# Token-mixing phase: new issue order for every engine, with head norms, value scaling and the mix norm rebuilt on transposes and free-dim reductions

A Trainium2 kernel in Tile, reviewed for correctness before it was run.

## The reference

~~~python
import math
import jax, jax.numpy as jnp
from jax import lax
import numpy as np
D_MODEL = 1024
BATCH = 1
SEQ = 512
DEPTH = 1
MIX_WIDTH = D_MODEL
FNET_WIDTH = MIX_WIDTH // 2
FNET_GROUPS = 4
FNET_GROUP_DIM = FNET_WIDTH // FNET_GROUPS
HEAD_DIM = 64
N_Q_HEADS = (MIX_WIDTH - FNET_WIDTH) // HEAD_DIM
N_KV_HEADS = 2
GQA_GROUP = N_Q_HEADS // N_KV_HEADS
ATTN_WIDTH = N_Q_HEADS * HEAD_DIM
KV_WIDTH = N_KV_HEADS * HEAD_DIM
IN_WIDTH = FNET_WIDTH + ATTN_WIDTH + 2 * KV_WIDTH
D_FF = 2752
GRID_W = 64
AXIS_DIM = HEAD_DIM // 2
ROPE_THETA = 10000.0
Q_BLOCK = 128
EPS = 1e-6
kernel_name = "hybrid_fnet_gqa_axial_macaron_encoder"
def rms_norm(x, g):
    xf = x.astype(jnp.float32)
    y = xf * lax.rsqrt(jnp.mean(xf * xf, axis=-1, keepdims=True) + EPS)
    return (y * g.astype(jnp.float32)).astype(x.dtype)
def swiglu(h, w_gate, w_up, w_down):
    return (jax.nn.silu(h @ w_gate) * (h @ w_up)) @ w_down
def axial_rope_tables(seq):
    rows = seq // GRID_W
    row_idx = jnp.repeat(jnp.arange(rows, dtype=jnp.float32), GRID_W)
    col_idx = jnp.tile(jnp.arange(GRID_W, dtype=jnp.float32), rows)
    inv_freq = ROPE_THETA ** (-jnp.arange(0, AXIS_DIM, 2, dtype=jnp.float32) / AXIS_DIM)
    ang_r = row_idx[:, None] * inv_freq[None, :]
    ang_c = col_idx[:, None] * inv_freq[None, :]
    return jnp.cos(ang_r), jnp.sin(ang_r), jnp.cos(ang_c), jnp.sin(ang_c)
def rotate(x, cos, sin):
    half = x.shape[-1] // 2
    x1, x2 = x[..., :half], x[..., half:]
    c = cos[None, :, None, :].astype(x.dtype)
    s = sin[None, :, None, :].astype(x.dtype)
    return jnp.concatenate([x1 * c - x2 * s, x1 * s + x2 * c], axis=-1)
def apply_axial_rope(x, tables):
    cr, sr, cc, sc = tables
    return jnp.concatenate([rotate(x[..., :AXIS_DIM], cr, sr),
                            rotate(x[..., AXIS_DIM:], cc, sc)], axis=-1)
def fourier_mixer(hf, fnet_w, fnet_b):
    b, s, _ = hf.shape
    g = hf.reshape(b, s, FNET_GROUPS, FNET_GROUP_DIM).astype(jnp.float32)
    mixed = jnp.real(jnp.fft.fft2(g, axes=(1, 3), norm="ortho")).astype(hf.dtype)
    out = jnp.einsum('bsgc,gcd->bsgd', mixed, fnet_w) + fnet_b[None, None]
    return out.reshape(b, s, FNET_WIDTH)
def gqa_attention(q, k, v, q_norm, k_norm):
    b, s, _ = q.shape
    q = rms_norm(q.reshape(b, s, N_Q_HEADS, HEAD_DIM), q_norm)
    k = rms_norm(k.reshape(b, s, N_KV_HEADS, HEAD_DIM), k_norm)
    v = v.reshape(b, s, N_KV_HEADS, HEAD_DIM)
    tables = axial_rope_tables(s)
    q = apply_axial_rope(q, tables)
    k = apply_axial_rope(k, tables)
    scale = 1.0 / math.sqrt(HEAD_DIM)
    n_blocks = s // Q_BLOCK
    qb = q.reshape(b, n_blocks, Q_BLOCK, N_KV_HEADS, GQA_GROUP, HEAD_DIM)
    qb = jnp.moveaxis(qb, 1, 0)
    def attend_block(q_blk):
        scores = jnp.einsum('bqhgd,bkhd->bhgqk', q_blk, k).astype(jnp.float32) * scale
        p = jax.nn.softmax(scores, axis=-1).astype(v.dtype)
        return jnp.einsum('bhgqk,bkhd->bqhgd', p, v)
    o = lax.map(attend_block, qb)
    o = jnp.moveaxis(o, 0, 1)
    return o.reshape(b, s, ATTN_WIDTH)
def setup_inputs(seed: int = 0) -> dict:
    key = jax.random.key(seed)
    ks = jax.random.split(key, 20)
    D, F = D_MODEL, D_FF
    nrm = lambda k, shape, fan_in: jax.random.normal(k, shape, jnp.float32) * fan_in ** -0.5
    gain = lambda k, n: 1.0 + 0.05 * jax.random.normal(k, (n,), jnp.float32)
    return {
        "x": jax.random.normal(ks[0], (BATCH, SEQ, D), jnp.float32),
        "ffn1_norm": gain(ks[1], D),
        "ffn1_w_gate": nrm(ks[2], (D, F), D),
        "ffn1_w_up": nrm(ks[3], (D, F), D),
        "ffn1_w_down": nrm(ks[4], (F, D), F),
        "mix_norm": gain(ks[5], D),
        "w_in": nrm(ks[6], (D, IN_WIDTH), D),
        "fnet_w": nrm(ks[7], (FNET_GROUPS, FNET_GROUP_DIM, FNET_GROUP_DIM), FNET_GROUP_DIM),
        "fnet_b": 0.02 * jax.random.normal(ks[8], (FNET_GROUPS, FNET_GROUP_DIM), jnp.float32),
        "q_norm": gain(ks[9], HEAD_DIM),
        "k_norm": gain(ks[10], HEAD_DIM),
        "w_out": nrm(ks[11], (MIX_WIDTH, D), MIX_WIDTH),
        "ffn2_norm": gain(ks[12], D),
        "ffn2_w_gate": nrm(ks[13], (D, F), D),
        "ffn2_w_up": nrm(ks[14], (D, F), D),
        "ffn2_w_down": nrm(ks[15], (F, D), F),
        "final_norm": gain(ks[16], D),
    }
def reference(x, ffn1_norm, ffn1_w_gate, ffn1_w_up, ffn1_w_down, mix_norm, w_in,
              fnet_w, fnet_b, q_norm, k_norm, w_out, ffn2_norm, ffn2_w_gate,
              ffn2_w_up, ffn2_w_down, final_norm):
    for _ in range(DEPTH):
        x = x + 0.5 * swiglu(rms_norm(x, ffn1_norm), ffn1_w_gate, ffn1_w_up, ffn1_w_down)
        h = rms_norm(x, mix_norm)
        u = h @ w_in
        o0 = FNET_WIDTH
        o1 = o0 + ATTN_WIDTH
        o2 = o1 + KV_WIDTH
        f_out = fourier_mixer(u[..., :o0], fnet_w, fnet_b)
        a_out = gqa_attention(u[..., o0:o1], u[..., o1:o2], u[..., o2:], q_norm, k_norm)
        x = x + jnp.concatenate([f_out, a_out], axis=-1) @ w_out
        x = x + 0.5 * swiglu(rms_norm(x, ffn2_norm), ffn2_w_gate, ffn2_w_up, ffn2_w_down)
    return rms_norm(x, final_norm)
_drawn_inputs = setup_inputs
def setup_inputs(seed=0):
    import zlib
    import numpy as np
    out = dict(_drawn_inputs(seed))
    spreads = {}
    factors = {'fnet_b': 4.642, 'q_norm': 8.0, 'k_norm': 8.0, 'ffn2_norm': 3.19}
    for name, (base, spread) in spreads.items():
        noise = np.random.default_rng([zlib.crc32(name.encode()), seed]).standard_normal(out[name].shape)
        drawn = base * np.exp(spread * noise) if base else spread * noise
        out[name] = __import__('jax').numpy.asarray(drawn.astype(out[name].dtype))
    for name, factor in factors.items():
        out[name] = (out[name] * factor).astype(out[name].dtype)
    return out
~~~

## The kernel before

This version passed the check below.

Parts that the change does not touch are left out, as marked.

~~~python
import concourse.bass as bass
import concourse.tile as tile
from concourse import mybir
from concourse._compat import with_exitstack
from concourse.masks import make_identity
F32 = mybir.dt.float32
F32R = mybir.dt.float32r
BF16 = mybir.dt.bfloat16
AF = mybir.ActivationFunctionType
ALU = mybir.AluOpType
AX = mybir.AxisListType
P = 128
S = 512
D = 1024
KD = D // P
F = 2752
NF = F // P
FT = F - NF * P
NC = 2 * NF + 1
HD = 64
EPS = 1e-6
WARM = 9
FURTHER = 48
FURTHER_IN = "f0", "f1", "f2", "f3"
ROOM = 64
NS = 12
GROUPS1 = ((0, "t", 1, 2), range(3, 9), range(9, 15), range(15, 21))
GROUPS2 = ((0, "t", 1), range(2, 8), range(8, 14), range(14, 21))
PLACES = 7
HALF = S // 2
USES = "a11", "a12", "s1", "s2", "s4", "s3", "a22"
PIECES = (0, 2, 2, 0, 2, 1, 1)
KH = KD // 2
SKIP = 16
LAST = 3
CUT = 1, P // 2
HI_DVE = ("f0", "f1")
SWAP_DMA = ("q1", "q2", "q3")
ORDERED = {getattr(mybir.EngineType, e) for e in ("PE", "DVE", "Activation", "Pool", "SP")}
ORDER = """
wk.r wq0.r wv.r wk.h wk.l wq0.h k.0 cos k.1 wv.h wq1.r wq0.l k.2 k.3 wv.l wq2.r k.4 k.5 k.6 k.7 k.sw k.rc k.rs
q0.0 f0.r q0.1 q0.2 q0.3 k.sq n1.c n1.m wq1.h n1.p wq1.l q0.4 q0.5 q0.6 q0.7 wq2.h q0.rc v.0 wq3.r q0.sw wq2.l
q1.0 k.pq k.s0 f2.r q0.rs q0.ah v.1 v.2 v.3 q0.sq q0.bh k.s1 k.s2 kw q0.al v.4 v.5 v.6 kp km n1.t n1.b v.7
wq3.h q0.bl pos vt wq3.l k1.2 q0.pq q1.1 q1.2 q0.s0 k1.0 k1.1 k1.3 vp q1.3 q1.4 q1.5 q1.6 q1.7 k0.0 k0.2 v0.h
k0.1 f1.r k0.3 s001 s000 q0.s1 q1.sw q0.s2 v0.l f0.h q1.sd s002 s010 m001 q1.sq q1.pq s003 q2.0 q2.1 q2.2 q2.3
m002 m010 q1.s0 e010 q2.4 q2.5 e001 q2.6 f0.l v1.h q2.7 m003 m000 e002 e003 s011 e000 t000 t001 h001 q1.rc
q1.rs v1.l q3.0 q2.sw f1.h f1.l m011 l001 h000 l000 q2.sd q2.sq t002 s012 m012 h002 fw.r l002 q1.ah q1.al
q2.rc q3.1 q3.2 q3.3 q3.4 q3.5 q3.6 q3.7 q1.bh q1.bl e012 s100 e011 s102 q2.rs q3.sw q3.rc s013 m013 t003 f2.h
q2.bh q1.s1 q1.s2 v000 v001 f00.0 f2.l v002 q3.sq m100 q2.pq e013 q3.sd m102 h003 l003 t010 q2.ah q2.al e100
t013 e102 s101 m101 e101 f00.1 q2.bl f00.u t011 h011 v003 q2.s0 s103 t012 q3.rs q3.bh l011 f02.0 m103 s110
q3.pq h010 l010 v010 v011 o00.c o00.a s201 h012 l012 s111 e103 q3.s0 t100 q3.bl h013 l013 q3.ah t102 h100 m110
v012 v013 o01.c f3.r f02.1 h102 l100 s112 q3.s1 m111 e111 o01.a t101 s113 z0.r z0.w l102 f01.0 h101 e110 m112
z0.p l101 q2.s1 v100 e112 v101 m113 e113 s203 s200 t103 r0.m r0.h f02.e h103 f02.h z1.r q3.s2 q2.s2 m200 z1.w
e200 l103 r0.l t110 h110 t112 q3.al f01.1 v102 m203 v103 o10.c m201 f01.u l110 o0.r s202 m202 h112 f03.0 o10.a
f03.1 f3.h v110 f03.e t113 e201 t111 f03.h s210 f3.l f03.l f10.0 f10.1 o1.r l112 s211 h111 l111 v111 h113 v112
e203 f10.u l113 s212 m210 m211 e202 t200 m212 t202 s300 f02.l e210 t201 h202 l202 e211 v113 m300 h200 f12.0
h201 l200 l201 f12.1 fw.h fw.l s213 m213 e212 s301 t203 o11.c z1.p v200 v201 v202 o11.a r1.m f12.e e213 t210
s303 h203 l203 e300 t211 h210 f11.0 h211 r1.h m301 l210 l211 s302 f12.h t212 v203 e301 m303 o20.c f13.0 m302
r1.l e302 f12.l s311 f11.1 h212 o20.a m311 z2.r t213 v210 f13.1 l212 s310 o0.h o0.l o3.r map0 o2.r h213 f11.u
l213 e303 t300 t302 f13.e o1.h m310 o1.l v211 v212 v213 t301 f13.h e310 f13.l d00 o21.c o21.a d10 map1 h302
z2.w l302 z2.p map0.h map0.l t303 h300 e311 s312 map1.h l300 v300 r2.m d20 h303 o2.h m312 d01 map1.l s313 d11
h301 l303 l301 v301 m313 d0.h d0.l v302 v303 c0.s e312 e313 t312 t311 o2.l d1.h d1.l o30.c c0.q c0.c d21 h312
o30.a o6.r t310 h310 l312 h311 c1.c c0.o c0.h d31 l310 t313 z3.r z3.w d2.h o4.r l311 c1.s c1.q v310 d30 d3.h
v311 h313 v312 c0.l y0.0 y1.0 d2.l c2.s r2.h c2.c c1.o l313 y2.0 v313 c1.h d3.l z3.p c2.q c3.c c2.o c2.h c1.l
c3.s c2.l y1.1 c3.q y0.1 o31.c y2.1 y2.2 c3.o c3.h c3.l y1.2 y1.3 y0.2 y0.3 y2.3 y0.4 r2.l y0.5 y0.6 o31.a
r3.m r3.h r3.l y0.7 o3.h o3.l y2.4 y2.5 y2.6 y1.4 y1.5 y1.6 y1.7 y1.x o4.h y3.0 o5.r y3.1 o4.l y3.2 y3.3 y3.4
y3.5 y2.7 o5.h y3.6 y3.7 o6.h y2.x o7.r y0.x o6.l y0.q y4.0 y4.1 y4.2 y4.3 y4.4 o5.l y4.5 y4.6 y4.7 y2.q y1.q
y4.x y3.x y5.0 y5.1 y5.2 y3.h o7.h y1.h o7.l y1.l y1.a y2.a y5.3 y6.0 y0.h y5.4 y0.l y3.q y3.a y4.h y5.5 y5.6
y5.7 y5.x y6.1 y6.2 y6.3 y6.4 y6.5 y6.6 y4.q y5.q y4.a y5.h y6.7 y6.x y6.h y7.0 y7.1 y7.2 y7.3 y6.q y4.l y2.h
y7.4 y7.5 y7.6 y7.7 y5.l y3.l y2.l y5.a y6.a y6.l y7.x y7.q y7.h y7.l y7.a
"""
def asf(ap):
    return ap.bitcast(F32)
@with_exitstack
def encoder(ctx, tc, A, out):
    nc = tc.nc
    cp = ctx.enter_context(tc.tile_pool(name="const", bufs=1))
    wp = ctx.enter_context(tc.tile_pool(name="weights", bufs=3))
    ring = cp.tile([P, NS * KD * P + 2 * ROOM], F32R, name="ring")
    taken = []
    def room(pool, n):
        pool.tile([P, n // 4], F32, name=f"room{len(rooms)}")
        rooms.append(n)
    rooms = []
    room(cp, 192)
    tp = ctx.enter_context(tc.tile_pool(name="temps", bufs=2))
    pp = ctx.enter_context(tc.tile_pool(name="psum", bufs=8, space=bass.MemoryType.PSUM))
    def bank(name):
        return pp.tile([P, S], F32, tag="bank", name=name)
    gx = cp.tile([P, 4 * KD + KD * S], F32, name="gx")
# ... lines 91 to 97 left out
    def run(steps):
        for _, f, a in steps:
            f(*a)
    def lows(lo, src, hi):
        nc.vector.tensor_tensor(out=lo, in0=src, in1=asf(hi), op=ALU.subtract)
    def slot_at(tile, i, rooms=0):
# ... lines 104 to 117 left out
    def raw_tile(src, name, n=KD):
        raw = wp.tile([P, KD, P], F32, tag="raw", name=f"raw_{name}")
        nc.sync.dma_start(out=raw[:, :n, :], in_=src)
        return raw
    def rest_by_dma(lo, hi, src):
        nc.scalar.activation(lo, asf(hi), AF.Copy, scale=-1.0)
        nc.gpsimd.dma_start(out=lo, in_=src, accum_op=ALU.add)
    def parts_of(n):
        return (slice(0, CUT[1]), slice(CUT[1], HALF)) if n == CUT[0] else (slice(0, HALF),)
    def weights(src, name, n=KD, raw=None, by_dma=False, skip=0):
        raw = raw or raw_tile(src, name, n)
        hi, lo = weight_slots(n, skip)
# ... lines 130 to 143 left out
    class Norm:
        def __init__(self, n):
            self.n = n
            self.acc = tp.tile([P, S], F32, tag="acc", name=f"acc{n}")
            self.r = cp.tile([P, 4], F32, name=f"r{n}")
            self.ms = cp.tile([P, 4], F32, name=f"ms{n}")
            self.rb = cp.tile([P, S], F32, tag="rb", bufs=2, name=f"rb{n}")
        def scale(self, k):
            self.scale_high(k)
            self.scale_low(k)
        def scale_high(self, k, by=None):
            g = gains[:, self.n, k : k + 1]
            if by:
# ... lines 157 to 164 left out
        def square(self, k, t=slice(0, S)):
            sq = self.acc if k == 0 else tp.tile([P, S], F32, tag="sq", name=f"sq{self.n}_{k}_{t.start}")
            nc.scalar.activation(sq[:, t], x[k][:, t], AF.Square)
            return sq
        def sums(self, k):
            sq = self.square(k)
            if k:
                nc.vector.tensor_tensor(out=self.acc, in0=self.acc, in1=sq, op=ALU.add)
        def add(self, k):
            self.scale(k)
            self.sums(k)
        def column(self, parts, c0=0, c1=4):
            ps = bank(f"ss{self.n}_{c0}")
            for c in range(c0, c1):
                self.sum(ps, c, parts)
            self.mean(ps, c0, c1)
            self.power(c0, c1)
        def sum(self, ps, c, parts, first=True, last=True, **how):
            for i, p in enumerate(parts):
                nc.tensor.matmul(
                    ps[:, 2 * c : 2 * c + 2], p[:, c * P : (c + 1) * P], ones,
                    start=first and i == 0, stop=last and i == len(parts) - 1, **how,
                )
        def mean(self, ps, c0, c1):
            cs = slice(c0, c1)
            nc.vector.tensor_scalar(
                out=self.ms[:, cs], in0=ps[:, 0:8].rearrange("p (c t) -> p c t", t=2)[:, cs, 0],
                scalar1=1.0 / D, scalar2=EPS, op0=ALU.mult, op1=ALU.add,
            )
        def power(self, c0, c1):
            cs = slice(c0, c1)
            nc.gpsimd.tensor_tensor(out=self.r[:, cs], in0=self.ms[:, cs], in1=mhalf[:, cs], op=ALU.pow)
        def turn(self, ps, c):
            r = self.r[:, c : c + 1].to_broadcast([P, P])
            nc.tensor.transpose(ps[:, c * P : (c + 1) * P], r, ident)
        def row(self, c0=0, c1=4):
            ps = bank(f"rp{self.n}_{c0}")
            for c in range(c0, c1):
# ... lines 203 to 205 left out
            return ps
        def rows(self, c0, c1):
            pss = [bank(f"rp{self.n}_{c0}{i}") for i in range(2)]
            for ps in pss:
# ... lines 210 to 214 left out
    def ffn(norm, after, wgu, wd, wdt, groups, opening, closing):
        n_ = norm.n
        n_plain = len(groups[0])
        with tc.tile_pool(name=f"act{n_}", bufs=1) as ap, tc.tile_pool(name=f"sums{n_}", bufs=2) as sp:
            room(ap, 192)
            at = ap.tile([P, PLACES, 2, S], F32R, name=f"at{n_}")
            room(ap, 192)
            rt = ap.tile([P, 7, 2, KH, HALF], F32R, name=f"rt{n_}")
# ... lines 223 to 239 left out
            def tail_weights():
                raw = wp.tile([P, D], F32, tag="raw", name=f"rawt{n_}")
# ... lines 242 to 246 left out
                for i in range(2):
                    c = slice(i * S, (i + 1) * S)
                    wt.append(tp.tile([P, S], F32R, tag="sq", name=f"wt{n_}_{i}"))
# ... lines 250 to 252 left out
            def operands(rp, i0, i1):
                for i in range(i0, i1):
                    b = sp.tile([P, 4, HALF], F32, tag="raw_g", name=f"b{n_}_{i}")
# ... lines 256 to 261 left out
                    t = sp.tile([P, 4, HALF], F32, tag=("s12", "s34")[i % 2], bufs=1, name=f"t{n_}_{i}")
# ... lines 263 to 280 left out
            def prepare(j):
                g = sp.tile([P, KD * P], F32, tag="raw_g", name=f"raw_g{n_}_{j}")
                u = wp.tile([P, KD * P], F32, tag="raw", name=f"raw_u{n_}_{j}")
# ... lines 284 to 286 left out
                s12 = sp.tile([P, 2 * S], F32, tag="s12", bufs=1, name=f"s12_{n_}_{j}")
                s34 = sp.tile([P, 2 * S], F32, tag="s34", bufs=1, name=f"s34_{n_}_{j}")
# ... lines 289 to 315 left out
            def seven(js, done):
# ... lines 317 to 330 left out
                def kept(ps, n, j):
                    t = sp.tile([P, HALF], F32, tag=n, name=f"{n}{n_}_{j}")
                    nc.scalar.copy(t, ps)
                    return t
                def step(j, w, n):
# ... lines 336 to 340 left out
                    elif n == 1:
                        ps = bank(f"p2{n_}_{j}")[:, :HALF]
                        multiply(ps, "a12", "b21", w, True)
                        b["g"] = tp.tile([P, S], F32, tag="g", name=f"g{n_}_{j}")
# ... lines 345 to 356 left out
                    elif n == 6:
                        multiply(b["r"], "s3", "t3", w, False)
                        b["u"] = tp.tile([P, S], F32, tag="u", name=f"u{n_}_{j}")
# ... lines 360 to 430 left out
            def finished(c):
                return sp.tile([P, D], F32, tag="raw_g", name=f"y{c}")
# ... lines 433 to 506 left out
    def evacuate(at, n_, pss, norm):
        g = tp.tile([P, S], F32, tag="g", name=f"g{n_}p")
        u = tp.tile([P, S], F32, tag="u", name=f"u{n_}p")
# ... lines 510 to 526 left out
    raws = [wp.tile([P, 2, 4, P], F32, tag="raw", name=f"raw_first{i}") for i in range(KH)]
# ... lines 528 to 533 left out
    ones = cp.tile([P, 2], F32, name="ones")
    nc.vector.memset(ones, 1.0)
    nc.scalar.activation(cp.tile([P, 2], F32, name="table"), ones, AF.Silu)
# ... lines 537 to 547 left out
    ident = cp.tile([P, P], F32, name="ident")
    make_identity(nc, ident)
    halves = cp.tile([P, 2], F32, name="halves")
# ... lines 551 to 553 left out
    mhalf = cp.tile([P, 8], F32, name="mhalf")
    nc.vector.memset(mhalf, -0.5)
    qkg = cp.tile([P, 2], F32, name="qkg")
    fb = cp.tile([P, 4], F32, name="fb")
    def opening1(gate, column, row):
# ... lines 559 to 565 left out
        def weight_lows(i, k):
            hi, lo = ws[i]
            lows(lo[:, k % 2], raws[i][:, k % 2], hi[:, k % 2])
        def products(k):
            hi, lo = ws[k // 2]
            passes = [(c, w, m) for w, m in ((hi, hh), (hi, hl), (lo, hh)) for c in range(4)]
            for n, (c, w, m) in enumerate(passes):
                if (k, n) == (6, 8):
                    sums()
                if (k, n) == (7, 4):
                    row()
                nc.tensor.matmul(
                    pss[c], w[:, k % 2, c], m[k], start=k == 0 and m is hh and w is hi,
                    stop=k == KD - 1 and w is lo,
                )
        ss = []
        def sums():
            ss.append(bank("ss0"))
            for c in range(4):
                n0.sum(ss[0], c, [n0.acc])
        with tc.manual_schedule(engines={mybir.EngineType.Activation, mybir.EngineType.DVE}):
            for k in range(KD):
# ... lines 588 to 598 left out
            n0.scale_low(KD - 1)
            n0.mean(ss[0], 0, 4)
            n0.power(0, 4)
            weight_lows(KH - 1, KD - 1)
# ... lines 603 to 606 left out
    with in_order():
        ffn(n0, n1, A["wgu1"], A["wd1"], A["wdt1"], GROUPS1, opening1, None)
    n2 = Norm(2)
    with tc.tile_pool(name="mix", bufs=1) as mp, tc.tile_pool(name="mixt", bufs=1) as mt:
        room(mp, 192)
        more_tile = mp.tile([P, 2 * KD * P + ROOM], F32R, name="more")
        more = [slot_at(more_tile, i) for i in range(2)]
        plain.extend(more)
        def temp(name):
            return mt.tile([P, S], F32, tag="t", bufs=9, name=name)
        cos = mp.tile([P, S], F32, name="cos")
        sin = mp.tile([P, S], F32, name="sin")
        chan = mp.tile([P, 4, P], F32R, name="chan")
        both = mp.tile([P, S], F32R, name="both")
        pos = mp.tile([P, 4 * 258 + 3 * 256], F32R, name="pos")
        room(mp, 32)
        coss = [[pos[:, (2 * p + i) * 258 : (2 * p + i + 1) * 258] for i in range(2)] for p in range(2)]
        sins = [[None, pos[:, 1032:1288]], [pos[:, 1288:1544], pos[:, 1544:1800]]]
        sc = mp.tile([P, 4, 10], F32, name="sc")
        room(mp, 32)
        ops = {}
        def op(name):
            def put(f):
                assert name not in ops, name
                ops[name] = f
                return f
            return put
        spare, held = [bank(f"mix{i}") for i in range(8)], {}
        def bank_for(name, readers=1):
            held[name] = [spare.pop(0), readers]
            return held[name][0]
        def read(name):
            held[name][1] -= 1
            if not held[name][1]:
                spare.append(held.pop(name)[0])
        raws, ws = {}, {}
        def weight_ops(name, src, n=KD):
# ... lines 644 to 655 left out
            def _():
                hi, lo = ws[name]
                lows(lo[:, :n, :], raws[name][:, :n, :], hi[:, :n, :])
        banks, rots, swaps, owns, sqs = {}, {}, {}, {}, {}
        def project_ops(c, name):
            weight_ops(f"w{name}", A["wins"][c])
            def step(k):
                if k == 0:
                    banks[name] = bank_for(name, {"v": 1, "k": 3, "q0": 3}.get(name, 2))
                whi, wlo = ws[f"w{name}"]
                product(banks[name], whi[:, k, :], wlo[:, k, :], hh[k], hl[k], k == 0, k == KD - 1)
            for k in range(KD):
                op(f"{name}.{k}")(lambda k=k: step(k))
        def rope_ops(name, g):
            by_dma = name in SWAP_DMA
            @op(f"{name}.sq")
            def _():
                sqs[name] = mt.tile([P, S], F32, tag="sqm", bufs=3, name=f"sq_{name}")
                nc.scalar.activation(sqs[name], banks[name], AF.Square)
                read(name)
            @op(f"{name}.sw")
            def _():
                swaps[name] = sw = tp.tile([P, S], F32, tag="g", name=f"sw_{name}")
                if by_dma:
                    owns[name] = mt.tile([P, S], F32, tag="own", name=f"own_{name}")
                    nc.scalar.activation(owns[name], banks[name], AF.Copy, scale=g)
                    read(name)
                    return
                for b in range(4):
                    o, i = b * 32, (b ^ 1) * 32
                    nc.scalar.activation(sw[o : o + 32], banks[name][i : i + 32], AF.Copy, scale=g[i : i + 32])
                read(name)
            if by_dma:
                @op(f"{name}.sd")
                def _():
                    for b in range(4):
                        o, i = b * 32, (b ^ 1) * 32
                        nc.sync.dma_start(out=swaps[name][o : o + 32], in_=owns[name][i : i + 32])
            @op(f"{name}.rc")
            def _():
                rots[name] = r = tp.tile([P, S], F32, tag="u", name=f"rot_{name}")
                if by_dma:
                    nc.vector.tensor_tensor(out=r, in0=owns[name], in1=cos, op=ALU.mult)
                else:
                    nc.vector.scalar_tensor_tensor(out=r, in0=banks[name], scalar=g, in1=cos, op0=ALU.mult, op1=ALU.mult)
                    read(name)
            @op(f"{name}.rs")
            def _():
                r, sw = rots[name], swaps[name]
                nc.vector.tensor_tensor(out=sw, in0=sw, in1=sin, op=ALU.mult)
                nc.vector.tensor_tensor(out=r, in0=r, in1=sw, op=ALU.add)
        def heads_ops(name, t, factor):
            v = sc[:, :, 2 * t : 2 * t + 2]
            rx = n1.r.unsqueeze(2).to_broadcast([P, 4, 2])
            @op(f"{name}.pq")
            def _():
                banks[f"pq{name}"] = pq = bank_for(f"pq{name}")
                for c in range(4):
                    nc.tensor.matmul(
                        pq[:, 2 * c : 2 * c + 2], sqs[name][:, c * P : (c + 1) * P], halves, start=True, stop=True
                    )
            @op(f"{name}.s0")
            def _():
                pq = banks[f"pq{name}"][:, 0:8].rearrange("p (c t) -> p c t", t=2)
                nc.vector.tensor_tensor(out=v, in0=pq, in1=rx, op=ALU.mult)
                read(f"pq{name}")
                nc.vector.tensor_tensor(out=v, in0=v, in1=rx, op=ALU.mult)
                nc.vector.tensor_scalar(out=v, in0=v, scalar1=1.0 / HD, scalar2=EPS, op0=ALU.mult, op1=ALU.add)
            @op(f"{name}.s1")
            def _():
                nc.gpsimd.tensor_tensor(out=v, in0=v, in1=mhalf.rearrange("p (c t) -> p c t", t=2), op=ALU.pow)
            @op(f"{name}.s2")
            def _():
                nc.vector.scalar_tensor_tensor(out=v, in0=v, scalar=factor, in1=rx, op0=ALU.mult, op1=ALU.mult)
        qa, qb = {}, {}
        def query_ops(t):
            name = f"q{t}"
            rope_ops(name, qkg[:, 0:1])
            @op(f"{name}.ah")
            def _():
                qa[t] = mp.tile([P, S], F32R, name=f"qa{t}")
                nc.scalar.copy(qa[t][0:HD], rots[name][0:HD])
            @op(f"{name}.al")
            def _():
                lows(qa[t][HD:P], rots[name][0:HD], qa[t][0:HD])
            @op(f"{name}.bh")
            def _():
                qb[t] = mp.tile([P, S], F32R, name=f"qb{t}")
                nc.scalar.copy(qb[t][HD:P], rots[name][HD:P])
            @op(f"{name}.bl")
            def _():
                lows(qb[t][0:HD], rots[name][HD:P], qb[t][HD:P])
        kw = tp.tile([P, 4, 2, HD], F32, tag="wide", bufs=1, name="kw")
        kst = [[mp.tile([P, S], F32R, name=f"ks{v}{o}") for o in range(2)] for v in range(2)]
        def key_ops():
            @op("kw")
            def _():
                nc.vector.tensor_copy(kw, sc[:, :, 0:2].unsqueeze(3).to_broadcast([P, 4, 2, HD]))
            @op("kp")
            def _():
                banks["kp"] = kp = bank_for("kp")
                for c in range(4):
                    nc.tensor.transpose(kp[:, c * P : (c + 1) * P], kw[:, c].rearrange("p a b -> p (a b)"), ident)
            @op("km")
            def _():
                nc.vector.tensor_tensor(out=rots["k"], in0=banks["kp"], in1=rots["k"], op=ALU.mult)
                read("kp")
            for v in range(2):
                own = slice(v * HD, (v + 1) * HD)
                oth = slice((1 - v) * HD, (2 - v) * HD)
                h1, h2 = kst[v]
                op(f"k{v}.0")(lambda own=own, h1=h1: nc.scalar.copy(h1[own], rots["k"][own]))
                op(f"k{v}.1")(lambda own=own, oth=oth, h1=h1: lows(h1[oth], rots["k"][own], h1[own]))
                op(f"k{v}.2")(lambda own=own, oth=oth, h2=h2: nc.scalar.copy(h2[oth], rots["k"][own]))
                op(f"k{v}.3")(lambda own=own, h1=h1, h2=h2: lows(h2[own], rots["k"][own], h1[own]))
        vst = mp.tile([P, 2, 4, 2, HD], F32R, name="vst")
        @op("vt")
        def _():
            rots["v"] = tp.tile([P, S], F32, tag="g", name="vt")
            nc.vector.tensor_tensor(out=rots["v"], in0=banks["v"], in1=n1.rb, op=ALU.mult)
            read("v")
        @op("vp")
        def _():
            banks["vp"] = vp = bank_for("vp", 2)
            for c in range(4):
                nc.tensor.transpose(vp[:, c * P : (c + 1) * P], rots["v"][:, c * P : (c + 1) * P], ident)
        def value_ops(v):
            def own():
                return banks["vp"].rearrange("p (c v e) -> p c v e", c=4, v=2)[:, :, v, :]
            op(f"v{v}.h")(lambda: nc.scalar.copy(vst[:, v, :, 0, :], own()))
            @op(f"v{v}.l")
            def _():
                lows(vst[:, v, :, 1, :], own(), vst[:, v, :, 0, :])
                read("vp")
        for v in range(2):
            value_ops(v)
        eh, el = ([[mp.tile([P, 2, 256], F32R, name=f"e{n}{h}{i}") for i in range(2)] for h in range(2)] for n in "hl")
        for i in range(4):
            weight_ops(f"f{i}", A["winf"][i].rearrange("p a (b c) -> p (a b) c", c=P))
        weight_ops("fw", A["fw"].rearrange("p (a b) -> p a b", b=P), 4)
        def fweights(i):
            return [w.rearrange("p (a b) c -> p a (b c)", a=4) for w in ws[f"f{i}"]]
        fes = {}
        def fproject_ops(h, c):
            cs = slice(c * P, (c + 1) * P)
            def half(i):
                if i == 0:
                    banks[f"f{h}{c}"] = bank_for(f"f{h}{c}")
                ps = banks[f"f{h}{c}"][:, 0:256]
                whi, wlo = fweights(2 * h + i)
                for a in range(4):
                    k = 4 * i + a
                    nc.tensor.matmul(ps, hh[k][:, cs], whi[:, a, :], start=k == 0, stop=False)
                    nc.tensor.matmul(ps, hl[k][:, cs], whi[:, a, :], start=False, stop=False)
                    nc.tensor.matmul(ps, hh[k][:, cs], wlo[:, a, :], start=False, stop=k == KD - 1)
            for i in range(2):
                op(f"f{h}{c}.{i}")(lambda i=i: half(i))
            r = n1.r[:, c : c + 1]
            if c < 2:
                @op(f"f{h}{c}.u")
                def _():
                    fes[h, c] = mt.tile([P, 256], F32, tag="fu", name=f"fu{h}{c}")
                    nc.scalar.activation(fes[h, c], banks[f"f{h}{c}"][:, 0:256], AF.Copy, scale=r)
                    read(f"f{h}{c}")
                return
            @op(f"f{h}{c}.e")
            def _():
                fes[h, c] = e = tp.tile([P, 2, 256], F32, tag="g", name=f"fe{h}{c}")
                for o, how in ((0, ALU.add), (1, ALU.subtract)):
                    nc.vector.scalar_tensor_tensor(
                        out=e[:, o], in0=banks[f"f{h}{c}"][:, 0:256], scalar=r, in1=fes[h, c - 2], op0=ALU.mult, op1=how
                    )
                read(f"f{h}{c}")
            op(f"f{h}{c}.h")(lambda: nc.scalar.copy(eh[h][c - 2], fes[h, c]))
            op(f"f{h}{c}.l")(lambda: lows(el[h][c - 2], fes[h, c], eh[h][c - 2]))
        mh, ml = ([e[g // 2][g % 2].rearrange("p a b -> p (a b)") for g in range(4)] for e in (eh, el))
        mapw = [(hh[0], hl[0]), (hh[1], hl[1])]
        def fold_ops(t):
            @op(f"map{t}")
            def _():
                banks[f"map{t}"] = bank_for(f"map{t}")
                whi, wlo = (w[:, :4, :].rearrange("p a b -> p (a b)") for w in ws["fw"])
                product(banks[f"map{t}"], chan[:, 2 * t, :], chan[:, 2 * t + 1, :], whi, wlo, True, True)
            op(f"map{t}.h")(lambda: nc.scalar.copy(mapw[t][0], banks[f"map{t}"]))
            @op(f"map{t}.l")
            def _():
                lows(mapw[t][1], banks[f"map{t}"], mapw[t][0])
                read(f"map{t}")
        def position_ops(g):
            gs = slice(g % 2 * P, (g % 2 + 1) * P)
            dh, dl = hh[2 + g % 2], hl[2 + g % 2]
            name = f"d{g}"
            def add(w, m, t):
                ps, first = banks[name], not started
                started.append(t)
                nc.tensor.matmul(
                    ps[:, t], w, m, start=first, stop=len(started) == 12, skip_group_check=True
                )
            started = []
# ... lines 855 to 875 left out
        def channel_ops(g):
# ... lines 877 to 887 left out
            def _():
                fos[g, 0] = mt.tile([P, 256], F32, tag="fq", name=f"fq{g}")
# ... lines 890 to 892 left out
            def _():
                q, pc = fos[g, 0], banks[f"pc{g}"]
                fos[g, 1] = o = tp.tile([P, S], F32, tag="g", name=f"fo{g}")
# ... lines 896 to 905 left out
        def score_ops(t, b, c):
# ... lines 907 to 915 left out
            def _():
                mxs[n] = mx = tp.tile([P, 1], F32, tag="mx", bufs=8, name=f"mx{n}")
# ... lines 918 to 920 left out
            def _():
                if t not in zs:
                    zs[t] = tp.tile([P, 4, 2], F32, tag="z", bufs=2, name=f"z{t}")
# ... lines 924 to 928 left out
        def turn_ops(t, b, kc):
# ... lines 930 to 936 left out
            def _():
                ph = mt.tile([P, S], F32R, tag="ph", bufs=3, name=f"ph{n}")
# ... lines 939 to 941 left out
            def _():
                pl = mt.tile([P, S], F32R, tag="pl", bufs=3, name=f"pl{n}")
# ... lines 944 to 946 left out
        def sum_ops(t):
# ... lines 948 to 951 left out
            def _():
                zw = tp.tile([P, 4, 2, HD], F32, tag="wide", bufs=1, name=f"zw{t}")
                nc.gpsimd.tensor_copy(zw, zs[t].unsqueeze(3).to_broadcast([P, 4, 2, HD]))
                zs[t] = zw
            @op(f"z{t}.p")
            def _():
                zps[t] = bank_for(f"z{t}")
                for c in range(4):
                    nc.tensor.transpose(zps[t][:, c * P : (c + 1) * P], zs[t][:, c].rearrange("p a b -> p (a b)"), ident)
        def attended_ops(t, b, kc):
            n = f"{t}{b}{kc}"
            @op(f"v{n}")
            def _():
                if kc == 0:
                    outs[t, b] = bank_for(f"o{t}{b}")
                w = vst[:, b, kc].rearrange("p a e -> p (a e)")
                for i, p in enumerate(parts[n]):
                    nc.tensor.matmul(outs[t, b], w, p, start=kc == 0 and i == 0, stop=kc == 3 and i == 1)
            if kc < 3:
                return
            own = slice(b * HD, (b + 1) * HD)
            @op(f"o{t}{b}.c")
            def _():
                if t not in pair:
                    pair[t] = tp.tile([P, S], F32, tag="u", name=f"oo{t}")
                nc.scalar.copy(pair[t][own], outs[t, b][HD:P])
            @op(f"o{t}{b}.a")
            def _():
                o = pair[t][own]
                nc.vector.tensor_tensor(out=o, in0=outs[t, b][0:HD], in1=o, op=ALU.add)
                read(f"o{t}{b}")
        def result_ops(t):
            @op(f"r{t}.m")
            def _():
                nc.vector.tensor_tensor(out=pair[t], in0=zps[t], in1=pair[t], op=ALU.mult)
                read(f"z{t}")
            op(f"r{t}.h")(lambda: nc.scalar.copy(qa[t], pair[t]))
            op(f"r{t}.l")(lambda: lows(qb[t], pair[t], qa[t]))
        def output_ops(d):
            weight_ops(f"o{d}", A["wo"][d])
            name = f"y{d}"
            def step(k):
                if k == 0:
                    banks[name] = bank_for(name)
                whi, wlo = ws[f"o{d}"]
                m = (mh[k], ml[k]) if k < 4 else (qa[k - 4], qb[k - 4])
                product(banks[name], whi[:, k, :], wlo[:, k, :], *m, k == 0, k == KD - 1)
            for k in range(KD):
                op(f"{name}.{k}")(lambda k=k: step(k))
            @op(f"{name}.x")
            def _():
                nc.vector.tensor_tensor(out=x[d], in0=banks[name], in1=x[d], op=ALU.add)
                read(name)
            op(f"{name}.h")(lambda: n2.scale_high(d))
            op(f"{name}.l")(lambda: n2.scale_low(d))
            @op(f"{name}.q")
            def _():
                sqs[name] = n2.square(d)
            if d:
                op(f"{name}.a")(lambda: nc.vector.tensor_tensor(out=n2.acc, in0=n2.acc, in1=sqs[name], op=ALU.add))
        scale = HD**-0.5
        for c, n in enumerate(("k", "q0", "q1", "q2", "q3", "v")):
            project_ops(c, n)
        rope_ops("k", qkg[:, 1:2])
        heads_ops("k", 0, 1.0)
        key_ops()
        for t in range(4):
            query_ops(t)
            heads_ops(f"q{t}", t + 1, scale)
            sum_ops(t)
            result_ops(t)
            fold_ops(t) if t < 2 else None
            channel_ops(t)
            position_ops(t)
            for b in range(2):
# ... lines 1027 to 1031 left out
        for d in range(KD):
            output_ops(d)
        @op("cos")
        def _():
            nc.sync.dma_start(out=cos, in_=A["cos"])
            nc.sync.dma_start(out=sin, in_=A["sin"])
        @op("n1.c")
        def _():
            banks["ss"] = bank_for("ss")
            for c in range(4):
                n1.sum(banks["ss"], c, [n1.acc])
        @op("n1.m")
        def _():
            n1.mean(banks["ss"], 0, 4)
            read("ss")
        op("n1.p")(lambda: n1.power(0, 4))
        @op("n1.t")
        def _():
            banks["rp"] = bank_for("rp")
            for c in range(4):
                n1.turn(banks["rp"], c)
        @op("n1.b")
        def _():
            nc.scalar.copy(n1.rb, banks["rp"])
            read("rp")
        @op("pos")
        def _():
            for t, n in ((chan, "chan"), (pos, "pos"), (both, "both")):
                nc.gpsimd.dma_start(out=t, in_=A[n])
        with tc.manual_schedule(engines=ORDERED):
            for name in ORDER.split():
# ... lines 1063 to 1068 left out
    def finish_half():
        t = slice(0, HALF)
        pr = n3.row(0, 2)
        for ks in (0, 1), (4, 5), (2, 3), (6, 7):
            if ks[0] in by_pool:
                for k in ks:
                    nc.gpsimd.tensor_tensor(out=x[k][:, t], in0=x[k][:, t], in1=n3.rb[:, t], op=ALU.mult)
                    nc.scalar.dma_start(out=first[:, k], in_=x[k][:, t])
            else:
                block = slice(ks[0], ks[-1] + 1)
                y = xt[:, block, t]
                nc.vector.tensor_tensor(out=y, in0=y, in1=pr[:, t].unsqueeze(1).to_broadcast(list(y.shape)), op=ALU.mult)
                nc.sync.dma_start(out=first[:, block], in_=y)
    def gained(k, t=slice(0, S)):
        nc.scalar.activation(x[k][:, t], x[k][:, t], AF.Copy, scale=gains[:, 3, k : k + 1])
    def closing(downs, residual, by_tokens, finished):
        n, fewer = LAST * P, KD - LAST
        gt = tp.tile([P, S], F32, tag="wide", bufs=1, name="gt")[:, :n]
# ... lines 1087 to 1090 left out
        for d, steps in downs:
# ... lines 1092 to 1094 left out
            residual(d, ps, t0)
            sq = n3.square(d, t0)
            nc.vector.tensor_tensor(out=n3.acc[:, t0], in0=n3.acc[:, t0], in1=sq[:, t0], op=ALU.add)
            gained(d, t0)
        turned = []
        squares = tp.tile([P, 4, 2], F32, tag="z", bufs=2, name="squares")[:, :, 0]
        def inverse(c, ps, z=None):
            sq = tp.tile([P, S], F32, tag="sq", name=f"sqt{c}")
            cs = slice(c, c + 1)
            nc.scalar.activation(sq[:, :n], ps[:, :n], AF.Square, scale=D**-0.5, accum_out=squares[:, cs])
            if c == 3:
                sums = bank("ss3_3")
                n3.sum(sums, c, [n3.acc])
                n3.mean(sums, c, c + 1)
                for a, b in (0, 3), (3, fewer):
                    pt = bank(f"xt{a}")
                    for k in range(a, b):
                        nc.tensor.transpose(pt[:, (k - a) * P : (k - a + 1) * P], x[k][:, c * P :], ident)
                    turned.append((a, pt[:, : (b - a) * P]))
            nc.vector.tensor_tensor(out=squares[:, cs], in0=squares[:, cs], in1=n3.ms[:, cs], op=ALU.add)
            nc.gpsimd.tensor_tensor(out=n3.r[:, cs], in0=squares[:, cs], in1=mhalf[:, cs], op=ALU.pow)
            if c == 3:
                nc.vector.tensor_tensor(out=z, in0=ps[:, :n], in1=gt, op=ALU.mult)
        def finish(c, ps):
            t = slice(c * P, (c + 1) * P)
# ... lines 1120 to 1137 left out
        z = tp.tile([P, S], F32, tag="u", name="z3")[:, :n]
# ... lines 1139 to 1235 left out
def kernel(**inputs):
# ... lines 1237 to 1242 left out
    aps = {
        n: nc.dram_tensor(f"in_{n}", a.shape, mybir.dt.from_np(a.dtype), kind="ExternalInput").ap()
        for n, a in arrays.items()
    }
    out = nc.dram_tensor("out_y", (2, P, KD * HALF), F32, kind="ExternalOutput").ap()
# ... lines 1248 to 1259 left out
~~~

## The change

The change re-plans the issue order of the whole mixing phase. It also shortens the norm chains. The row norm is folded into each head norm as an epsilon term `HD * EPS * ms`, so the two multiplies by `n1.r` and the `.s2` ops vanish. The squares are summed by PE transposes and a VectorE reduction. Values are scaled per token after their transpose, so the broadcast row `n1.rb` and its two ops are no longer needed.

~~~diff
--- before.py
+++ after.py
@@ -37,38 +37,38 @@
 HI_DVE = ("f0", "f1")
 SWAP_DMA = ("q1", "q2", "q3")
 ORDERED = {getattr(mybir.EngineType, e) for e in ("PE", "DVE", "Activation", "Pool", "SP")}
 ORDER = """
-wk.r wq0.r wv.r wk.h wk.l wq0.h k.0 cos k.1 wv.h wq1.r wq0.l k.2 k.3 wv.l wq2.r k.4 k.5 k.6 k.7 k.sw k.rc k.rs
-q0.0 f0.r q0.1 q0.2 q0.3 k.sq n1.c n1.m wq1.h n1.p wq1.l q0.4 q0.5 q0.6 q0.7 wq2.h q0.rc v.0 wq3.r q0.sw wq2.l
-q1.0 k.pq k.s0 f2.r q0.rs q0.ah v.1 v.2 v.3 q0.sq q0.bh k.s1 k.s2 kw q0.al v.4 v.5 v.6 kp km n1.t n1.b v.7
-wq3.h q0.bl pos vt wq3.l k1.2 q0.pq q1.1 q1.2 q0.s0 k1.0 k1.1 k1.3 vp q1.3 q1.4 q1.5 q1.6 q1.7 k0.0 k0.2 v0.h
-k0.1 f1.r k0.3 s001 s000 q0.s1 q1.sw q0.s2 v0.l f0.h q1.sd s002 s010 m001 q1.sq q1.pq s003 q2.0 q2.1 q2.2 q2.3
-m002 m010 q1.s0 e010 q2.4 q2.5 e001 q2.6 f0.l v1.h q2.7 m003 m000 e002 e003 s011 e000 t000 t001 h001 q1.rc
-q1.rs v1.l q3.0 q2.sw f1.h f1.l m011 l001 h000 l000 q2.sd q2.sq t002 s012 m012 h002 fw.r l002 q1.ah q1.al
-q2.rc q3.1 q3.2 q3.3 q3.4 q3.5 q3.6 q3.7 q1.bh q1.bl e012 s100 e011 s102 q2.rs q3.sw q3.rc s013 m013 t003 f2.h
-q2.bh q1.s1 q1.s2 v000 v001 f00.0 f2.l v002 q3.sq m100 q2.pq e013 q3.sd m102 h003 l003 t010 q2.ah q2.al e100
-t013 e102 s101 m101 e101 f00.1 q2.bl f00.u t011 h011 v003 q2.s0 s103 t012 q3.rs q3.bh l011 f02.0 m103 s110
-q3.pq h010 l010 v010 v011 o00.c o00.a s201 h012 l012 s111 e103 q3.s0 t100 q3.bl h013 l013 q3.ah t102 h100 m110
-v012 v013 o01.c f3.r f02.1 h102 l100 s112 q3.s1 m111 e111 o01.a t101 s113 z0.r z0.w l102 f01.0 h101 e110 m112
-z0.p l101 q2.s1 v100 e112 v101 m113 e113 s203 s200 t103 r0.m r0.h f02.e h103 f02.h z1.r q3.s2 q2.s2 m200 z1.w
-e200 l103 r0.l t110 h110 t112 q3.al f01.1 v102 m203 v103 o10.c m201 f01.u l110 o0.r s202 m202 h112 f03.0 o10.a
-f03.1 f3.h v110 f03.e t113 e201 t111 f03.h s210 f3.l f03.l f10.0 f10.1 o1.r l112 s211 h111 l111 v111 h113 v112
-e203 f10.u l113 s212 m210 m211 e202 t200 m212 t202 s300 f02.l e210 t201 h202 l202 e211 v113 m300 h200 f12.0
-h201 l200 l201 f12.1 fw.h fw.l s213 m213 e212 s301 t203 o11.c z1.p v200 v201 v202 o11.a r1.m f12.e e213 t210
-s303 h203 l203 e300 t211 h210 f11.0 h211 r1.h m301 l210 l211 s302 f12.h t212 v203 e301 m303 o20.c f13.0 m302
-r1.l e302 f12.l s311 f11.1 h212 o20.a m311 z2.r t213 v210 f13.1 l212 s310 o0.h o0.l o3.r map0 o2.r h213 f11.u
-l213 e303 t300 t302 f13.e o1.h m310 o1.l v211 v212 v213 t301 f13.h e310 f13.l d00 o21.c o21.a d10 map1 h302
-z2.w l302 z2.p map0.h map0.l t303 h300 e311 s312 map1.h l300 v300 r2.m d20 h303 o2.h m312 d01 map1.l s313 d11
-h301 l303 l301 v301 m313 d0.h d0.l v302 v303 c0.s e312 e313 t312 t311 o2.l d1.h d1.l o30.c c0.q c0.c d21 h312
-o30.a o6.r t310 h310 l312 h311 c1.c c0.o c0.h d31 l310 t313 z3.r z3.w d2.h o4.r l311 c1.s c1.q v310 d30 d3.h
-v311 h313 v312 c0.l y0.0 y1.0 d2.l c2.s r2.h c2.c c1.o l313 y2.0 v313 c1.h d3.l z3.p c2.q c3.c c2.o c2.h c1.l
-c3.s c2.l y1.1 c3.q y0.1 o31.c y2.1 y2.2 c3.o c3.h c3.l y1.2 y1.3 y0.2 y0.3 y2.3 y0.4 r2.l y0.5 y0.6 o31.a
-r3.m r3.h r3.l y0.7 o3.h o3.l y2.4 y2.5 y2.6 y1.4 y1.5 y1.6 y1.7 y1.x o4.h y3.0 o5.r y3.1 o4.l y3.2 y3.3 y3.4
-y3.5 y2.7 o5.h y3.6 y3.7 o6.h y2.x o7.r y0.x o6.l y0.q y4.0 y4.1 y4.2 y4.3 y4.4 o5.l y4.5 y4.6 y4.7 y2.q y1.q
-y4.x y3.x y5.0 y5.1 y5.2 y3.h o7.h y1.h o7.l y1.l y1.a y2.a y5.3 y6.0 y0.h y5.4 y0.l y3.q y3.a y4.h y5.5 y5.6
-y5.7 y5.x y6.1 y6.2 y6.3 y6.4 y6.5 y6.6 y4.q y5.q y4.a y5.h y6.7 y6.x y6.h y7.0 y7.1 y7.2 y7.3 y6.q y4.l y2.h
-y7.4 y7.5 y7.6 y7.7 y5.l y3.l y2.l y5.a y6.a y6.l y7.x y7.q y7.h y7.l y7.a
+wk.r wq0.r wk.h wq0.h wk.l k.0 wq1.r wq0.l k.1 k.2 k.3 q0.0 k.4 wv.r f3.r q0.1 k.5 k.6 k.7 q0.2 q0.3 wq1.h
+n1.c q0.4 k.sq q0.5 q0.6 k.pq wq3.r wv.h wq1.l cos q1.0 k.sw wv.l n1.m k.s0 q0.7 wq2.r q1.1 k.rc q0.sq q1.2
+q1.3 k.rs k.s1 wq2.h v.0 f0.r q1.4 q0.rc q0.sw kw v.1 v.2 kp wq2.l km q1.5 k1.0 q0.pq q1.6 q0.rs q1.7 q2.0
+q0.s0 k1.3 v.3 k1.2 k0.0 q1.sw k1.1 v.4 q0.ah q0.bh q1.sq k0.1 q2.1 k0.2 v.5 k0.3 q1.sd q0.s1 q2.2 q0.al q2.3
+q1.rc s003 wq3.h s002 q0.bl s001 s010 s000 q1.rs v.6 m003 e003 q2.4 v.7 s012 f1.r wq3.l q2.5 vt m002 m001
+q2.6 s013 f0.h q2.7 m000 q1.bh m013 f1.h e002 e000 f0.l f1.l q3.0 e001 e013 q3.1 q1.ah n1.p q3.2 q3.3 q2.sw
+t003 q1.pq vp h003 f00.0 q2.sq q3.4 q1.al q1.s0 m012 m010 t000 t001 q2.sd f00.1 vs q1.s1 s011 l003 e010 v.h
+h001 q3.5 h000 f2.r e012 q2.rc v.l m011 l000 q2.rs e011 f00.u s103 q3.6 q2.bh m103 l001 fw.r q3.7 f02.0 s102
+q1.bl q3.sw f2.h v000 m102 q2.bl f02.1 s110 q3.rc f01.0 q3.sq q3.sd f02.e f03.0 s113 t002 m110 e103 f01.1
+q3.rs f3.h m113 v001 h002 l002 e102 s111 e110 f3.l q3.pq e113 o0.r f01.u m111 f03.1 q2.ah q3.s0 t011 q2.pq
+t010 f03.e h011 s213 l011 v002 f03.h s101 q3.ah v003 f2.l q2.al e111 m101 z0.r q2.s0 h010 t013 f10.0 o00.c
+h013 f03.l l013 q2.s1 q3.bh e101 t012 f10.1 q3.al f10.u s100 f12.0 f12.1 pos m100 l010 m213 s112 v010 f02.h
+f13.0 q3.bl h012 o00.a m112 f11.0 f12.e q3.s1 e100 f02.l z0.w fw.h e213 l012 v011 t103 o0.h t100 e112 fw.l
+h103 s211 o0.l v012 f12.h t102 v013 m211 t101 l103 h100 o01.c f11.1 e211 h102 map0 l100 o01.a f12.l s203
+f11.u f13.1 v100 l102 m203 s212 map0.h h101 map0.l e203 f13.e z1.r m212 d00 f13.h s201 map1 map1.h e212 l101
+s202 d01 m201 d0.h m202 e201 map1.l d0.l v101 t110 v102 f13.l t111 s200 c0.s h110 l110 o1.r o2.r h111 c0.c
+c0.q v103 o3.r t112 o1.h s302 l111 c0.o t113 o10.c z1.w m200 h112 c0.h e200 m302 d20 e202 c0.l z0.p d21 v110
+v111 l112 r0.m d10 h113 l113 d2.h t200 e302 d11 v112 h200 d2.l s210 d1.h v113 o10.a l200 d1.l t202 t201 o11.c
+m210 h202 c1.s c1.q c1.c h201 o11.a l202 e210 v200 c1.o t203 h203 s311 l201 c2.c c2.s l203 t211 c2.q c2.o
+z1.p v201 c2.h t210 s310 m311 h210 r1.m v202 e311 s312 c2.l m312 v203 c1.h y0.0 d30 h211 d31 e312 s303 m310
+l210 s313 o4.r l211 m303 t213 v210 c1.l d3.h e310 h213 v211 d3.l t212 m313 y0.1 e303 c3.c h212 l212 r1.h s300
+y0.2 c3.s e313 l213 t311 m300 o6.r v212 o1.l t310 c3.q e300 t312 v213 y1.0 h310 z2.r y1.1 c3.o z2.w r0.h l310
+s301 h311 t313 c3.h r0.l h313 o20.c c3.l l311 o21.c y1.2 m301 e301 y0.3 r1.l l313 v310 y0.4 h312 z3.r y1.3
+t300 t301 v311 l312 o20.a o2.h o21.a t303 o2.l h300 y0.5 l300 h301 v312 y1.4 z2.p t302 h302 v313 l301 h303
+v300 z3.w z3.p r2.m v301 l302 o31.c r2.h y2.0 v302 l303 r2.l v303 o5.r o31.a y2.1 y1.5 o30.c o30.a r3.m r3.h
+y0.6 r3.l y1.6 y2.2 o7.r y2.3 y0.7 y0.x y1.7 o3.h y2.4 o4.h o3.l o4.l y2.5 y2.6 y2.7 o5.h y3.0 y0.h y3.1 y2.x
+y4.0 y0.l y2.h y1.x y2.l y3.2 y3.3 y3.4 y0.q y4.1 y4.2 o5.l y4.3 y4.4 y4.5 y4.6 y3.5 y5.0 y1.h y3.6 y3.7 y5.1
+y5.2 y3.x y4.7 y1.q o6.h y5.3 o6.l y3.h y2.q y4.x y3.q y5.4 y1.a y6.0 o7.h y6.1 y5.5 y6.2 o7.l y5.6 y6.3 y6.4
+y4.h y6.5 y6.6 y2.a y4.q y5.7 y3.a y1.l y5.x y7.0 y4.a y6.7 y4.l y5.h y6.x y7.1 y3.l y7.2 y7.3 y7.4 y7.5 y6.h
+y7.6 y6.l y5.q y5.a y6.q y7.7 y5.l y7.x y6.a y7.q y7.h y7.a y7.l
 """
 def asf(ap):
     return ap.bitcast(F32)
 @with_exitstack
@@ -622,9 +622,10 @@
         room(mp, 32)
         coss = [[pos[:, (2 * p + i) * 258 : (2 * p + i + 1) * 258] for i in range(2)] for p in range(2)]
         sins = [[None, pos[:, 1032:1288]], [pos[:, 1288:1544], pos[:, 1544:1800]]]
         sc = mp.tile([P, 4, 10], F32, name="sc")
-        room(mp, 32)
+        eps_ms = mp.tile([P, 4], F32, name="eps_ms")
+        room(mp, 16)
         ops = {}
         def op(name):
             def put(f):
                 assert name not in ops, name
@@ -703,31 +704,25 @@
             def _():
                 r, sw = rots[name], swaps[name]
                 nc.vector.tensor_tensor(out=sw, in0=sw, in1=sin, op=ALU.mult)
                 nc.vector.tensor_tensor(out=r, in0=r, in1=sw, op=ALU.add)
-        def heads_ops(name, t, factor):
+        def heads_ops(name, t):
             v = sc[:, :, 2 * t : 2 * t + 2]
-            rx = n1.r.unsqueeze(2).to_broadcast([P, 4, 2])
+            er = eps_ms.unsqueeze(2).to_broadcast([P, 4, 2])
             @op(f"{name}.pq")
             def _():
                 banks[f"pq{name}"] = pq = bank_for(f"pq{name}")
                 for c in range(4):
-                    nc.tensor.matmul(
-                        pq[:, 2 * c : 2 * c + 2], sqs[name][:, c * P : (c + 1) * P], halves, start=True, stop=True
-                    )
+                    nc.tensor.transpose(pq[:, c * P : (c + 1) * P], sqs[name][:, c * P : (c + 1) * P], ident)
             @op(f"{name}.s0")
             def _():
-                pq = banks[f"pq{name}"][:, 0:8].rearrange("p (c t) -> p c t", t=2)
-                nc.vector.tensor_tensor(out=v, in0=pq, in1=rx, op=ALU.mult)
+                pq = banks[f"pq{name}"].rearrange("p (c t e) -> p c t e", c=4, t=2)
+                nc.vector.tensor_reduce(out=v, in_=pq, axis=AX.X, op=ALU.add)
                 read(f"pq{name}")
-                nc.vector.tensor_tensor(out=v, in0=v, in1=rx, op=ALU.mult)
-                nc.vector.tensor_scalar(out=v, in0=v, scalar1=1.0 / HD, scalar2=EPS, op0=ALU.mult, op1=ALU.add)
+                nc.vector.tensor_tensor(out=v, in0=v, in1=er, op=ALU.add)
             @op(f"{name}.s1")
             def _():
                 nc.gpsimd.tensor_tensor(out=v, in0=v, in1=mhalf.rearrange("p (c t) -> p c t", t=2), op=ALU.pow)
-            @op(f"{name}.s2")
-            def _():
-                nc.vector.scalar_tensor_tensor(out=v, in0=v, scalar=factor, in1=rx, op0=ALU.mult, op1=ALU.mult)
         qa, qb = {}, {}
         def query_ops(t):
             name = f"q{t}"
             rope_ops(name, qkg[:, 0:1])
@@ -749,9 +744,12 @@
         kst = [[mp.tile([P, S], F32R, name=f"ks{v}{o}") for o in range(2)] for v in range(2)]
         def key_ops():
             @op("kw")
             def _():
-                nc.vector.tensor_copy(kw, sc[:, :, 0:2].unsqueeze(3).to_broadcast([P, 4, 2, HD]))
+                nc.vector.tensor_scalar(
+                    out=kw, in0=sc[:, :, 0:2].unsqueeze(3).to_broadcast([P, 4, 2, HD]),
+                    scalar1=HD**0.5, scalar2=None, op0=ALU.mult,
+                )
             @op("kp")
             def _():
                 banks["kp"] = kp = bank_for("kp")
                 for c in range(4):
@@ -771,25 +769,27 @@
         vst = mp.tile([P, 2, 4, 2, HD], F32R, name="vst")
         @op("vt")
         def _():
             rots["v"] = tp.tile([P, S], F32, tag="g", name="vt")
-            nc.vector.tensor_tensor(out=rots["v"], in0=banks["v"], in1=n1.rb, op=ALU.mult)
+            nc.scalar.copy(rots["v"], banks["v"])
             read("v")
         @op("vp")
         def _():
-            banks["vp"] = vp = bank_for("vp", 2)
+            banks["vp"] = vp = bank_for("vp")
             for c in range(4):
                 nc.tensor.transpose(vp[:, c * P : (c + 1) * P], rots["v"][:, c * P : (c + 1) * P], ident)
-        def value_ops(v):
-            def own():
-                return banks["vp"].rearrange("p (c v e) -> p c v e", c=4, v=2)[:, :, v, :]
-            op(f"v{v}.h")(lambda: nc.scalar.copy(vst[:, v, :, 0, :], own()))
-            @op(f"v{v}.l")
-            def _():
-                lows(vst[:, v, :, 1, :], own(), vst[:, v, :, 0, :])
-                read("vp")
-        for v in range(2):
-            value_ops(v)
+        @op("vs")
+        def _():
+            nc.vector.tensor_tensor(
+                out=rots["v"].rearrange("p (c e) -> p c e", c=4),
+                in0=banks["vp"].rearrange("p (c e) -> p c e", c=4),
+                in1=n1.r.unsqueeze(2).to_broadcast([P, 4, P]), op=ALU.mult,
+            )
+            read("vp")
+        def values():
+            return rots["v"].rearrange("p (c v e) -> p v c e", c=4, v=2)
+        op("v.h")(lambda: nc.scalar.copy(vst[:, :, :, 0, :], values()))
+        op("v.l")(lambda: lows(vst[:, :, :, 1, :], values(), vst[:, :, :, 0, :]))
         eh, el = ([[mp.tile([P, 2, 256], F32R, name=f"e{n}{h}{i}") for i in range(2)] for h in range(2)] for n in "hl")
         for i in range(4):
             weight_ops(f"f{i}", A["winf"][i].rearrange("p a (b c) -> p (a b) c", c=P))
         weight_ops("fw", A["fw"].rearrange("p (a b) -> p a b", b=P), 4)
@@ -1008,17 +1008,16 @@
             def _():
                 sqs[name] = n2.square(d)
             if d:
                 op(f"{name}.a")(lambda: nc.vector.tensor_tensor(out=n2.acc, in0=n2.acc, in1=sqs[name], op=ALU.add))
-        scale = HD**-0.5
         for c, n in enumerate(("k", "q0", "q1", "q2", "q3", "v")):
             project_ops(c, n)
         rope_ops("k", qkg[:, 1:2])
-        heads_ops("k", 0, 1.0)
+        heads_ops("k", 0)
         key_ops()
         for t in range(4):
             query_ops(t)
-            heads_ops(f"q{t}", t + 1, scale)
+            heads_ops(f"q{t}", t + 1)
             sum_ops(t)
             result_ops(t)
             fold_ops(t) if t < 2 else None
             channel_ops(t)
@@ -1036,25 +1035,18 @@
             nc.sync.dma_start(out=cos, in_=A["cos"])
             nc.sync.dma_start(out=sin, in_=A["sin"])
         @op("n1.c")
         def _():
-            banks["ss"] = bank_for("ss")
+            banks["ss"] = ss = bank_for("ss")
             for c in range(4):
-                n1.sum(banks["ss"], c, [n1.acc])
+                nc.tensor.transpose(ss[:, c * P : (c + 1) * P], n1.acc[:, c * P : (c + 1) * P], ident)
         @op("n1.m")
         def _():
-            n1.mean(banks["ss"], 0, 4)
+            nc.vector.tensor_reduce(out=n1.ms, in_=banks["ss"].rearrange("p (c e) -> p c e", c=4), axis=AX.X, op=ALU.add)
             read("ss")
+            nc.vector.tensor_scalar(out=n1.ms, in0=n1.ms, scalar1=1.0 / D, scalar2=EPS, op0=ALU.mult, op1=ALU.add)
+            nc.vector.tensor_scalar(out=eps_ms, in0=n1.ms, scalar1=HD * EPS, scalar2=None, op0=ALU.mult)
         op("n1.p")(lambda: n1.power(0, 4))
-        @op("n1.t")
-        def _():
-            banks["rp"] = bank_for("rp")
-            for c in range(4):
-                n1.turn(banks["rp"], c)
-        @op("n1.b")
-        def _():
-            nc.scalar.copy(n1.rb, banks["rp"])
-            read("rp")
         @op("pos")
         def _():
             for t, n in ((chan, "chan"), (pos, "pos"), (both, "both")):
                 nc.gpsimd.dma_start(out=t, in_=A[n])
~~~

## The check

The check is the build for the chip, then a run in the instruction-level simulator with its race detector on. The run must end, and the outputs must be finite and agree with the reference within bounds. The ways it can end:

A. it passes
B. a data race: two accesses to the same memory (SBUF, PSUM or DRAM) that nothing orders, a PSUM bank conflict among them
C. a semaphore race: a wait that different increments can meet, or an increment or clear that is not ordered with a wait and can change what the wait sees
D. deadlock or hang: instructions wait on each other for ever, whether the build finds the cycle, the simulator stops, or the run times out
E. NaN or inf turns up in an output or on the way
F. wrong values: finite, but they differ from the reference by more than the check allows
G. a read of memory that was never written or still holds another tile's data, or an access out of bounds
H. the build refuses the kernel: no space, an operand or instruction that the hardware rules do not allow, or a check of the builder such as low-precision accumulation
I. the chip stops the program with an error

## The review, before the run

**New arithmetic (safe).** With unscaled projections u and r = ms^-0.5, the normed head is u·8/sqrt(sum u² + 64·EPS·ms).
- `eps_ms` is `HD * EPS` times `n1.ms`, and ms already contains EPS.
- Keys get the 8 through `scalar1=HD**0.5`. For queries, 8 cancels the old `scale`, so dropping `.s2` is right.
- `n1.m` precedes `k.s0`. `n1.p` precedes `f00.u` and `vs`.

**Shapes (safe).**
- `pq` viewed as `p c t e` with e=64 reduces to [P,4,2], which matches `v`.
- `ss` reduces 128 columns per chunk into [P,4].
- `vs` multiplies token-major data by `n1.r[p,c]`. Its in-place write follows the transposes that read `rots["v"]`.
- `values()` is [P,2,4,64], like `vst[:, :, :, 0, :]`, with three free dims.

**PSUM banks (safe through the crowded stretch).** `spare` holds eight. Counting `bank_for` against `read`, the list reaches eight held at `f00.0`, `t001`, `s011`, `t002`, `f13.0`, `f11.0` and `t101`, never nine. From `d00` on it falls at times to two and reaches eight again, as at `v210`, but never nine.

**Weight slots (safe, assuming three hi/lo pairs in turn, since the slot code is not shown).** `wv.h` follows `k.7`, `wq2.h` follows `q0.7` and `f0.h` follows `v.7`. `f3.h` follows `f03.0`, `o0.h` follows `f11.0`, and `o3.h` follows `y0.7`.

**Tile slots.** Some first writes now stand before the release they need:
- `wq3.r` before `wq1.l`, and `o4.r` before `o1.l` (tag `raw`, three slots).
- `e101` before `t012` (tag `t`, nine slots).
- `z1.w` before `z0.p` (tag `wide`, one slot).
- `y3.q` before `y1.a` (tag `sq`, two slots).

In each case the releasing op is on another engine and needs nothing the blocked engine issues later. Per-engine order therefore makes progress. Tags `g`, `u`, `own`, `fu` and `z` are free in time.

**Space.** `eps_ms` plus a room of 16 replaces a room of 32. Padding of small tiles could add 32 bytes per partition, a small risk. `n1.rb` is never written now, and nothing visible reads it.

**Shared storage in the Fourier path (least trust).** `mh, ml` are not separate tiles. They are `e[g // 2][g % 2]` over `eh` and `el`, so `mh[0]` is all of `eh[0][0]` and `mh[2]` is all of `eh[1][0]`.

`position_ops(g)` picks 128 of 256 columns with `gs` from `g % 2`. Groups 0 and 1 must therefore both read `eh[0]`, and groups 2 and 3 both read `eh[1]`. Each needs both token blocks. The channel results must end in `mh[k]`/`ml[k]`, because `y{d}.{k}` multiplies those for k < 4. So `c0.h`/`c0.l` must come after `d00 d01 d10 d11`, and `c2.h`/`c2.l` after `d20 d21 d30 d31`.

The old order obeys this. `d11` is well before `c0.h`, and `d31 … d30 d3.h` come before `c2.h`.

The new order reads `h112 c0.h e200 m302 d20 e202 c0.l z0.p d21 v110 v111 l112 r0.m d10 … d11`. Group 1's position transform therefore starts after `eh[0][0]` and `el[0][0]` hold group 0's finished output. The same happens later: `c2.h … c2.l m312 v203 c1.h y0.0 d30 h211 d31`.

The writers of `mh` are in omitted lines, but no other mapping rescues it. When `c0.h` runs, only `d0` is complete and all four `eh` tiles still have readers.

Tile keeps the written order, so `d10` waits for `c0.h` and reads its result. That is a properly ordered read of initialised data: no race, no NaN, no stale-tile error. Half the token input of groups 1 and 3 is replaced by unrelated values of order one. This spreads through the position DFT and `w_out` into every output, far beyond rounding error.

**Chances:** A 9%, B 1%, C 1%, D 5%, E 1%, F 75%, G 2%, H 5%, I 1%.

Forecast: F

## The result

The version gave wrong values.

~~~text
output 0 (1, 512, 1024): relative error 2.878e-01 (under 2e-2 is asked for); farthest at (0, 388, 254): -2.205660104751587 for -0.737531304359436
~~~

## Why

**The fault is in `ORDER`: two Fourier groups are transformed over positions after part of their input has been overwritten.**

The storage is shared. `mh, ml` are built as `e[g // 2][g % 2]` over `eh` and `el`, so `mh[0]` is the whole of `eh[0][0]` and `mh[2]` is the whole of `eh[1][0]`. The tiles hold the folded projections first, written by `f{h}{c}.h` and `f{h}{c}.l`. Later they hold the Fourier results, which the output projection reads: `m = (mh[k], ml[k]) if k < 4 else (qa[k - 4], qb[k - 4])`.

Each of the two tiles of `eh[h]` holds two blocks of 256 columns and serves two groups. `position_ops(g)` picks its 128 with `gs = slice(g % 2 * P, (g % 2 + 1) * P)`. Groups 0 and 1 therefore read `eh[0]`, and groups 2 and 3 read `eh[1]`. A group's result may go into its `mh` tile only when both groups of that half have finished reading that tile.

The old order keeps this: `d00`, `d10`, `d01` and `d11` all precede `c0.h`, and `d20` to `d31` all precede `c2.h`. The new order does not:

- `c0.h e200 m302 d20 e202 c0.l z0.p d21 v110 v111 l112 r0.m d10`, with `d11` later still. Both `d1` steps follow the write of `mh[0]` and `ml[0]`.
- `c2.h t210 s310 m311`, then `c2.l m312 v203 c1.h y0.0 d30 h211 d31`. Both `d3` steps follow the write of `mh[2]` and `ml[2]`.

`mh[1]` and `mh[3]` are not hit: `c1.h` comes after `d11`, and `c3.h` after `d31`.

Dependencies follow code order, so the position matmuls of groups 1 and 3 that read `eh[0][0]`, `el[0][0]`, `eh[1][0]` and `el[1][0]` wait for these writes and then read finished output of groups 0 and 2 in place of that half of their own folded input. The reads are ordered, initialised and finite, so the race detector has nothing to report. The wrong sums pass through `d1.h`, `d3.h`, the channel steps and `w_out` into the output. The run ends with `relative error 2.878e-01` against 2e-2.

**Unrelated lines.** The rebuilt norms agree with the reference on paper. The norm's eight, the root of 64, sits in `scalar1=HD**0.5` for keys and cancels the old score scale for queries. `eps_ms` carries `HD * EPS` times `n1.ms`, the mean square with `EPS` added. The token-wise value scaling in `vs` also agrees.

**Repair.** None is shown. The smallest, not run, is in `ORDER` alone: move `c0.h` and `c0.l` to just after `d11`, and `c2.h` and `c2.l` to just after `d31`. They still precede `y0.0` and `y0.2`, which read `mh[0]` and `mh[2]`. This would cure the cause, because every reader of the folded input would come before its overwriting. Separate result tiles would also do it, at the cost of SBUF space.

**Not settled.** The lines that write `mh` and `ml`, and the calls that give the `d` matmuls their operands, are left out above. That `c{g}.h` and `c{g}.l` are the writers is inferred from their names, from the reads in `output_ops` and from the old order. The size 0.288 and the place (0, 388, 254) were not derived, and no run isolates this fault from a second one.

## On a chip

The fault would do the same harm on a chip: as far as this fault goes, the program should finish with wrong output and no error. This rests on the code, since the engines carry out correctly ordered instructions in an order that is wrong for the shared tiles.

## The review in hindsight

The forecast was right and named the cause. The deciding step was to treat `mh, ml` as second names for `eh` and `el`, and then to use `gs` to see that two groups read each tile. That turned into a rule on `ORDER`: `c0.h` after all of `d0` and `d1`, and `c2.h` after all of `d2` and `d3`. The old string meets the rule and the new one breaks it twice.

The second deciding step was the letter. Seeing that `d10` is ordered after `c0.h` ruled out a race from this fault, and `mh[0]` being the same tile as `eh[0][0]` ruled out a stale-tile error, which left wrong values.

One claim went further than its support. The review called the replacing values "unrelated values of order one", but their size was not worked out. The printed error shows that the effect was far above the bound, not how large those values were.

## What to carry to other kernels

When a change re-plans an issue order, list every buffer that carries two names or two lives, and check that all readers of the first life come before the first write of the second. A dependency tracker that follows code order keeps a misplaced overwrite properly ordered, so the race detector has nothing to report about it; here the comparison of values caught it. Compare old and new order pair by pair for such buffers, and include readers that take only a slice, because the slice chosen by `g % 2` here meant two groups reading each tile.
